# A change to a kernel

A Trainium2 kernel in Tile. Each change is traced through the code before it is run; then its result is given, and at the end why.

## The inputs

From the reference program:

~~~python
D_MODEL = 1024
BATCH = 1
SEQ = 512
DEPTH = 2
MLSTM_HEADS = 4
MLSTM_QK_DIM = 64
MLSTM_V_DIM = 128
MLSTM_QK_W = MLSTM_HEADS * MLSTM_QK_DIM
MLSTM_W = MLSTM_HEADS * MLSTM_V_DIM
MLSTM_CHUNK = 128
QK_CONV = 4
FORGET_BIAS = 3.0
ATTN_HEADS = 8
ATTN_KV_HEADS = 2
ATTN_HEAD_DIM = 64
ATTN_W = ATTN_HEADS * ATTN_HEAD_DIM
ATTN_KV_W = ATTN_KV_HEADS * ATTN_HEAD_DIM
WINDOW = 128
ROPE_THETA = 10000.0
MIX_W = MLSTM_W + ATTN_W
SPLITS = (MLSTM_QK_W, MLSTM_QK_W, MLSTM_W, MLSTM_W, 2 * MLSTM_HEADS, ATTN_W, ATTN_KV_W, ATTN_KV_W)
IN_W = sum(SPLITS)
D_FF = 2816
FFN_CONV = 3
EPS = 1e-6
GRID_W = 64
CTX_LEN = 256
D_MIX = D_MODEL
HEAD_DIM = 64
POOL_GROUPS = 4
POOL_WINDOWS = (2, 4, 8, 16)
POOL_DIM = D_MIX // 4
POOL_GROUP_DIM = POOL_DIM // POOL_GROUPS
NA_HEADS = (D_MIX - POOL_DIM) // 2 // HEAD_DIM
NA_DIM = NA_HEADS * HEAD_DIM
NA_KH = 8
NA_KW = 16
RET_HEADS = (D_MIX - POOL_DIM - NA_DIM) // HEAD_DIM
RET_DIM = RET_HEADS * HEAD_DIM
RET_CHUNK = 128
CONV_W = 3
def setup_inputs(seed=0):
    out = dict(first_inputs(seed))
    for name, value in second_inputs(seed + 1).items():
        if name != "x":
            out[name + "_2"] = value
    return out
def setup_inputs(seed=0):
    import zlib
    import numpy as np
    out = dict(_drawn_inputs(seed))
    spreads = {}
    factors = {'attn_sinks': 2.714,
     'b_mod_2': 3.808,
     'norm1_g_2': 8.0,
     'pool_scale_2': 8.0,
     'na_rpb_2': 31.717,
     'ret_decay_fwd_2': 3.651,
     'ret_decay_bwd_2': 3.618,
     'ret_gn_g_2': 8.0,
     'norm2_g_2': 8.0,
     'conv_b_2': 8.0,
     'final_g_2': 8.083}
    for name, (base, spread) in spreads.items():
        noise = np.random.default_rng([zlib.crc32(name.encode()), seed]).standard_normal(out[name].shape)
        drawn = base * np.exp(spread * noise) if base else spread * noise
        out[name] = __import__('jax').numpy.asarray(drawn.astype(out[name].dtype))
    for name, factor in factors.items():
        out[name] = (out[name] * factor).astype(out[name].dtype)
    return out
~~~

## The kernel

This version passes the check below. Parts that the changes do not touch are left out, as marked.

~~~python
import heapq
from contextlib import ExitStack
import numpy as np
import concourse.bass as bass
import concourse.tile as tile
from concourse import mybir
from concourse.masks import make_identity
from concourse._compat import with_exitstack
F32 = mybir.dt.float32
F32R = mybir.dt.float32r
AF = mybir.ActivationFunctionType
ALU = mybir.AluOpType
AX = mybir.AxisListType.X
P = 128
# ... lines 15 to 17 left out
NT = S // P
# ... lines 19 to 23 left out
D_SQ = 1080
D_RSQ = 990
D_TURN = 1575
D_EV = 1500
NW = 5
NRAW = 4
# ... lines 30 to 41 left out
Q = {"swa": 2600, "ctx": 612, "na": 1218, "ret": 6600, "mod": 19000, "mod0": 30000.0, "cn": 18000, "gates": 1750, "fill": 11520, "na1": 1600, "na2": 6253, "na3": 2116, "sw1": 1400, "sw2": 3135, "sw3": 1250, "cx1": 1080, "cx2": 2160, "cx3": 1557}
# ... lines 43 to 67 left out
def plan():
# ... lines 69 to 89 left out
    for l in range(2):
# ... lines 91 to 99 left out
        if l == 0:
            b2b(1, 1)
# ... lines 102 to 112 stand in the diff
            s = n.s
# ... lines 114 to 117 left out
    def start(n, i):
        s, nc = n.s, n.s.nc
# ... lines 120 to 137 stand in the diff
        ps = s.ax()
# ... lines 139 to 144 left out
        for j in range(0 if h and n.b is None else 4):
            k = h * 4 + j
            src = ps[:, j * P:(j + 1) * P]
            if n.b is None:
# ... lines 149 to 155 stand in the diff
        c = slice(i % 2 * P, i % 2 * P + P)
        if n.t == 512:
            dst = [(m, n.hh[:, i // 2, h * 4:h * 4 + 4, c], n.hl[:, i // 2, h * 4:h * 4 + 4, c])]
        else:
            dst = [(m[:, q * 2:q * 2 + 2, :], n.hh[h * 2 + q][:, :, c], n.hl[h * 2 + q][:, :, c]) for q in range(2)]
# ... lines 161 to 168 stand in the diff
                return n.hh[:, :, k, :], n.hl[:, :, k, :]
            return n.hh[:, c0 // 256, k, :], n.hl[:, c0 // 256, k, :]
        return n.hh[k // 2][:, k % 2, :], n.hl[k // 2][:, k % 2, :]
    def act(n):
        def act(k, t):
            h, lo = n.mov(k, t * P, 256)
            c = slice(t % 2 * P, t % 2 * P + P)
            return h[:, c], lo[:, c]
# ... lines 177 to 183 stand in the diff
        s.flip = 0
        s.now = 0.0
        s.heap = []
# ... lines 187 to 197 left out
        s.free = 4
        nc = s.nc
        s.xs = []
        for i in range(NT):
# ... lines 202 to 208 stand in the diff
                nc.sync.dma_start(s.xs[step], a["x"][step * P:(step + 1) * P])
            elif step == NT:
# ... lines 211 to 219 left out
        nc.vector.memset(s.mhalf, -0.5)
# ... lines 221 to 226 stand in the diff
            if callable(x):
                if t:
                    s.later(t, x)
                else:
                    x()
            else:
                t += x
    def when(s, cond, fn, step=400):
        if cond():
            fn()
        else:
            s.later(step, lambda: s.when(cond, fn, step))
# ... lines 239 to 245 left out
        ready = Q["mod0"]
# ... lines 247 to 270 left out
    def nm(s, p):
        s.uid += 1
        return f"{p}{s.uid}"
    def fix(s, shape, name, dt=F32):
        return s.sb.tile(shape, dt, tag=name, name=s.nm(name), bufs=1)
    def u(s, shape=(P, 512), dt=F32):
# ... lines 277 to 284 left out
    def tag(s, tag, shape, bufs, dt=F32):
        return s.sb.tile(list(shape), dt, tag=tag, name=s.nm(tag), bufs=bufs)
# ... lines 287 to 289 left out
    def done(s, held=None):
        if held is None:
            s.free += 1
# ... lines 293 to 301 stand in the diff
    def row(s, dst, key):
        o, n = ROW[key]
# ... lines 304 to 333 left out
        lo = s.tag("wl", [P, 1024], NW, F32R)
# ... lines 335 to 377 left out
    def split(s, src, shape, h=None, l=None):
# ... lines 379 to 384 left out
    def mm3(s, ps, a, b, first, last):
        (ah, al), (bh, bl) = a, b
        mm = s.nc.tensor.matmul
# ... lines 388 to 393 stand in the diff
            w = []
            for gi, n in enumerate(groups):
# ... lines 396 to 398 left out
                for c0 in range(0, n.t, step):
                    yield from s.until(lambda: n.done * P >= c0 + step)
                    c = slice(c0, c0 + step)
                    for j, (key, evs) in enumerate(some):
# ... lines 403 to 405 left out
                        for k in range(8):
                            kc = slice(k * P, (k + 1) * P)
# ... lines 408 to 414 stand in the diff
                            s.done(evs[gi](pss[j]))
        for n in groups:
            yield from s.until(lambda: n.done >= len(n.xs))
        for key, evs in items[len(some):]:
            wh, wl = s.load_w(key)
            for gi, n in enumerate(groups):
                t = n.t
                yield from s.until(lambda: s.free > 0)
                ps = s.mm()
                for k in range(8):
# ... lines 425 to 431 stand in the diff
    def b_tiles(s, keys, n, act, nt, ev, res=0, k0=0, pss=None, stop=True, ready=None):
        if pss is None:
            yield from s.until(lambda: s.free >= nt)
            pss = [s.mm() for _ in range(nt)]
        ns = 3 * n / 2.37
# ... lines 437 to 440 left out
        for i, key in enumerate(keys):
# ... lines 442 to 446 left out
            for j in range(2):
                k = k0 + 2 * i + j
                c = slice(j * n, (j + 1) * n)
# ... lines 450 to 456 stand in the diff
        for t in range(nt):
            if ready:
                yield from s.until(lambda: ready(t))
            for kk, wh, wl in w:
                for j in range(2):
# ... lines 462 to 468 stand in the diff
    def down(s, keys, act, ready, tiles, ev):
# ... lines 470 to 473 left out
        def part(n, k0, k1):
# ... lines 475 to 478 left out
            for k in range(k0, k1):
# ... lines 480 to 483 left out
# ... lines 484 to 490 stand in the diff
# ... lines 491 to 495 left out
    def rsq(s, ss, n, more=0.0):
# ... lines 497 to 500 left out
        nc.gpsimd.tensor_tensor(out=r, in0=e, in1=s.mhalf[:, :n], op=ALU.pow)
        return r
# ... lines 503 to 519 stand in the diff
        nc = s.nc
        items = []
        hold, share = {}, {}
        def ev(f, half, gi, ps):
# ... lines 524 to 535 left out
            def conv():
                for j, q in ((1, 1), (2, 0)) if causal else ((1, 0), (-1, 2)):
                    o, i = (slice(j, t), slice(0, t - j)) if j > 0 else (slice(0, t + j), slice(-j, t))
                    nc.vector.scalar_tensor_tensor(out=c[:, o], in0=ps[:, i], scalar=w[q], in1=c[:, o],
# ... lines 540 to 549 stand in the diff
            def out():
                h, lo = s.pack(2, t)
                nc.scalar.copy(h, c)
                nc.vector.tensor_sub(lo, c, h.bitcast(F32))
# ... lines 554 to 560 stand in the diff
                items.append(((up, (l, 2 * f + half)),
                              [lambda ps, f=f, half=half, gi=gi: ev(f, half, gi, ps) for gi in range(len(groups))]))
        return items
    def ffn(s, l, up, dn, taps, groups, causal, bias, make_sinks, parts, early=None):
# ... lines 565 to 589 left out
    def b1_sink(s, xs, gbc, after):
# ... lines 591 to 593 left out
        sq = [s.ti(2) for _ in range(nt)]
# ... lines 595 to 602 left out
        def last(half, t, ps):
# ... lines 604 to 613 left out
            def square():
                nc.scalar.activation(s.junk()[:, :512], y, AF.Square, scale=1.0 / 32.0,
                                     accum_out=sq[t][:, half:half + 1])
# ... lines 617 to 631 stand in the diff
        def add(half, t, ps, eng):
            x = xs[t]
            c = slice(half * 512, half * 512 + 512)
            o = s.u()
            nc.vector.tensor_mul(o, ps, gate[half])
            eng.tensor_add(x[:, c], x[:, c], o)
        def first(i, half, t, ps):
            add(half, t, ps, nc.gpsimd)
# ... lines 640 to 648 stand in the diff
        pss = [s.mm() for _ in range(nt)]
# ... lines 650 to 654 left out
        yield from s.b_tiles([(w, (l, 1, i)) for i in range(4)], 512, act, nt, lambda t, ps: last(1, t, ps), 4)
# ... lines 656 to 686 left out
        th = s.ti(16)
        nc.scalar.activation(th, cc, AF.Tanh, scale=0.5)
# ... lines 689 to 700 left out
        s.bias = []
# ... lines 702 to 706 left out
    def mod(s, l):
# ... lines 708 to 719 left out
        ps = s.ax()
# ... lines 721 to 738 left out
        for j in range(12):
            for half in range(2):
                for i in range(2):
# ... lines 742 to 744 left out
                    for e in range(2):
                        q = i * 2 + e
                        g = slice(q * 32, q * 32 + 32)
                        nc.tensor.matmul(ps[g, :], s.cpad[:, half * 4 + q, 22 - 2 * j:54 - 2 * j],
# ... lines 749 to 754 stand in the diff
# ... lines 755 to 759 left out
        for half in range(2):
# ... lines 761 to 768 left out
    def gates1(s, l, zg, got):
# ... lines 770 to 772 left out
        g3 = gt.rearrange("p (t h) -> p t h", h=8)
        nc.vector.tensor_add(g3, zg.rearrange("p (t h) -> p t h", h=8), gb[:, :].unsqueeze(1).to_broadcast([P, NT, 8]))
        lf = s.ti(16)
        lf3 = lf.rearrange("p (t h) -> p t h", h=4)
        tmp = s.ti(16)
        t3 = tmp.rearrange("p (t h) -> p t h", h=4)
        nc.scalar.activation(t3, g3[:, :, 4:], AF.Abs)
# ... lines 780 to 786 stand in the diff
        for src in (g3, lf3):
            ps = s.ax()
# ... lines 789 to 794 left out
        b, a, m, wi, ws, bm = [s.u((4, 512)) for _ in range(6)]
        mi = s.ti(NT + 1, 4)
        nc.vector.memset(mi[:, 0:1], 0.0)
        def chunk(c):
# ... lines 799 to 806 left out
            nc.vector.tensor_scalar(out=wi[:, cs], in0=m[:, cs], scalar1=-1.0, scalar2=mi[:, c:c + 1],
# ... lines 808 to 817 stand in the diff
                s.tr(ps[:, c * 4:c * 4 + 4], bm[:, c * P:(c + 1) * P])
                s.tr(ps[:, 16 + c * 4:16 + c * 4 + 4], a[:, c * P:(c + 1) * P])
# ... lines 820 to 825 left out
    def q_rope(s, t, z, qts):
        nc = s.nc
        x3 = z.rearrange("p (h d) -> p h d", d=64)
        ta = s.u((P, 8, 64))
        tb = s.u((P, 8, 64))
        zr = s.u()
# ... lines 832 to 834 left out
        def add():
            nc.vector.tensor_add(
                zr.rearrange("p (j g d) -> p g j d", j=4, g=2),
                ta.rearrange("p (g j) d -> p g j d", j=4),
                tb.rearrange("p (g j) d -> p g j d", j=4))
        def turn():
            ps = s.ax()
            for j in range(4):
                s.tr(ps[:, j * P:(j + 1) * P], zr[:, j * P:(j + 1) * P])
# ... lines 844 to 850 stand in the diff
# ... lines 851 to 854 left out
        ta = s.u((P, NT, 2, 64))
        tb = s.u((P, NT, 2, 64))
# ... lines 857 to 859 left out
        kt = s.u()
        st = {}
        def kturn():
            pk = s.ax()
# ... lines 864 to 870 stand in the diff
                st[n] = [None] * 4
# ... lines 872 to 878 stand in the diff
# ... lines 879 to 881 left out
        bs = []
# ... lines 883 to 891 left out
        def soft(g, ps):
# ... lines 893 to 908 left out
            def norm():
                nc.vector.tensor_add(den, den, es)
# ... lines 911 to 919 stand in the diff
                for i in range(2):
                    for c in range(nb):
                        s.tr(pt[:, (i * nb + c) * P:(i * nb + c + 1) * P], bs[g][:, i, c * P:(c + 1) * P])
                o = s.u()
                if g == 0:
                    nc.scalar.copy(o[:, :2 * ks], pt[:, :2 * ks])
                else:
# ... lines 927 to 933 stand in the diff
                for c in range(nb):
                    for i in range(2):
                        q = i * nb + c
                        s.mmc(po[:, j * P:(j + 1) * P], i, zv[:, k0 // P + c, j // 2 * 64:j // 2 * 64 + 64],
                              pts[j][:, q * P:(q + 1) * P], c == 0, c == nb - 1)
            outs[n] = s.split(po, (P, 512))
        score()
    def mlstm(s, gates, qk, vm, gs, outs):
        nc = s.nc
        en, wi, ws, (mh, ml), ac = gates
        wib, wsb, qw, kwt, pts = [None] * 2, [None] * 2, [None] * 2, [None] * 2, [None] * 4
        st = [s.tag("cst", [P, 129], 2) for _ in range(2)]
        def spread(hp):
            for src, dst in ((ws, wsb), (wi, wib)):
                ps = s.ax()
                s.mmf(ps, s.sel2[:, hp, :], src)
                w = s.u()
                nc.scalar.activation(w, ps, AF.Exp)
                dst[hp] = w
            kw = s.u()
            nc.vector.scalar_tensor_tensor(out=kw, in0=qk[2 + hp], scalar=0.125, in1=wsb[hp],
                                           op0=ALU.mult, op1=ALU.mult)
# ... lines 956 to 962 stand in the diff
                s.tr(ps[:, c * P:(c + 1) * P], kw[:, c * P:(c + 1) * P])
            kt = s.u()
            nc.scalar.copy(kt, ps)
            kwt[hp] = kt
# ... lines 967 to 978 left out
        def heads(hp):
            q, k = qk[hp], qk[2 + hp]
            ws = [decay(hp * 2 + i) for i in range(2)]
            pss = [s.ax() for _ in range(2)]
            for c in range(NT):
                cs = slice(c * P, (c + 1) * P)
                for i in range(2):
                    hs = slice(i * 64, i * 64 + 64)
                    s.mmf(pss[i][:, cs], k[hs, cs], q[hs, cs], ns=0.5)
            for i in range(2):
# ... lines 989 to 994 stand in the diff
            den = s.ti(4)
            n4 = num.rearrange("p (hp i e) -> p i hp e", hp=2, i=2)
# ... lines 997 to 1012 left out
            if c < NT - 1:
                for hp in range(2):
# ... lines 1015 to 1019 left out
                    if c == 0:
                        nc.vector.tensor_copy(st[hp], pc[:, :129])
                    else:
# ... lines 1023 to 1030 stand in the diff
            r = s.ti(4)
            nc.vector.reciprocal(r, t)
            sq = s.u()
            nc.scalar.activation(sq, num, AF.Square)
            ss = s.ti(4)
            nc.vector.reduce_sum(ss, sq.rearrange("p (h e) -> p h e", e=P), axis=AX)
            r2 = s.ti(4)
# ... lines 1038 to 1060 stand in the diff
        qts = [None] * NT
        vm = [None] * NT
        gs = [None] * NT
        got = {}
        def ev_qk(f, ps):
# ... lines 1066 to 1068 left out
            def tap(j):
                nc.vector.scalar_tensor_tensor(
                    out=c[:, j:], in0=ps[:, :S - j], scalar=s.v("qkw", l, (3 - j) * 4 + f), in1=c[:, j:],
                    op0=ALU.mult, op1=ALU.add)
            def sig():
                nc.scalar.activation(th, c, AF.Tanh, scale=0.5)
            def gate():
# ... lines 1076 to 1082 stand in the diff
                got["zk"] = s.u((P, NT, 2, 64))
                got["zv"] = s.u((P, NT, P))
                got["zg"] = s.ti(32)
            nc.scalar.copy(got["zk"][:, t].rearrange("p g d -> p (g d)"), ps[:, :P])
            nc.vector.tensor_copy(got["zv"][:, t, :], ps[:, P:2 * P])
            nc.vector.tensor_copy(got["zg"][:, t * 8:t * 8 + 8], ps[:, 2 * P:2 * P + 8])
# ... lines 1089 to 1095 stand in the diff
            nc.scalar.copy(v[:, :, :P], ps.rearrange("p (h e) -> p h e", e=P))
# ... lines 1097 to 1105 left out
        act = norm.act()
        yield from s.b_tiles([("w1q", (l, j)) for j in range(4)], 512, act, NT, ev_q, 4,
# ... lines 1108 to 1114 stand in the diff
        yield from s.b_tiles([("w1o", (l, j)) for j in range(4)], 512, act, NT, ev_o, 1)
        yield from s.until(lambda: "gates" in got)
# ... lines 1117 to 1125 left out
    def block1_ffn(s, l, xs, norm, after, early=None):
# ... lines 1127 to 1173 left out
        got = {}
# ... lines 1175 to 1178 left out
        got[key] = x
    def rotary(s, x, t, dst):
        nc = s.nc
        x4 = x.rearrange("p (h a u d) -> p h a u d", h=6, a=2, u=2)
        ta = s.u((P, 6, 64))
        tb = s.u((P, 6, 64))
# ... lines 1185 to 1189 left out
        nc.vector.tensor_mul(ta, x.rearrange("p (h d) -> p h d", d=64),
                             s.cos2[:, t:t + 1, :].to_broadcast([P, 6, 64]))
# ... lines 1192 to 1198 stand in the diff
        for j in range(2):
# ... lines 1200 to 1205 left out
        def prod():
# ... lines 1207 to 1211 left out
            if c + 1 in st:
                nc.scalar.copy(st[c + 1][f, :], ps[f, :384])
# ... lines 1214 to 1220 stand in the diff
        nc.gpsimd.memset(b[:, :8], 0.0)
# ... lines 1222 to 1224 left out
    def pool_mix(s, l, f, b, t, out):
# ... lines 1226 to 1251 left out
        def prod():
# ... lines 1253 to 1257 left out
            nc.scalar.activation(h[:, :t], ps[:, :t], AF.Copy, scale=sc)
# ... lines 1259 to 1265 stand in the diff
        nc.scalar.activation(g, ps[:, :384], AF.Tanh, scale=0.5)
# ... lines 1267 to 1269 left out
    def ret_chunk(s, c, rc, q, k, v, gate, st, outs):
        nc = s.nc
        hold = {}
        def turn():
# ... lines 1274 to 1282 left out
            for src in (k[c], q[c]):
                ps = s.ax()
                for p in range(3):
                    s.tr(ps[:, p * P:(p + 1) * P], src[:, p * P:(p + 1) * P])
# ... lines 1287 to 1293 stand in the diff
            for j in range(2):
# ... lines 1295 to 1307 left out
            for i in range(2):
# ... lines 1309 to 1315 stand in the diff
                o = py[:, h * 64:h * 64 + 64]
# ... lines 1317 to 1322 left out
            y = s.u((P, 6, 64))
# ... lines 1324 to 1340 stand in the diff
                s.tr(pt[:, p * P:(p + 1) * P], y2[:, p * P:(p + 1) * P])
            outs[c] = s.split(pt[:, :384], (P, 384))
        turn()
    def ctx_attn(s, q3, k3, v2, outs, pace):
        nc = s.nc
        hold = {}
# ... lines 1347 to 1356 left out
        def soft(t, h, ps):
# ... lines 1358 to 1362 left out
            def norm():
# ... lines 1364 to 1370 stand in the diff
                s.tr(pt[:, c * P:(c + 1) * P], p[:, c * P:(c + 1) * P])
            if h % 2 == 0:
                hold[t, h // 2] = s.u()
# ... lines 1374 to 1380 stand in the diff
                for i in range(2):
                    s.mmc(po[:, :P], i, v2[c][:, (j * 2 + i) * 64:(j * 2 + i) * 64 + 64],
                          o[:, i * 256 + c * P:i * 256 + (c + 1) * P], c == 0, c == 1)
            if t == 0:
                hold[j] = s.pack(2, 256)
            h, lo = hold[j]
            c = slice(t * P, (t + 1) * P)
            nc.scalar.copy(h[:, c], po[:, :P])
            nc.vector.tensor_sub(lo[:, c], po[:, :P], h[:, c].bitcast(F32))
            if t:
                outs[j] = (h, lo)
        pair(0)
    def neigh(s, l, p, q, k, vw, ck, cv2, outs, pace):
# ... lines 1394 to 1396 left out
        hold = {}
# ... lines 1398 to 1422 left out
        def soft(cb, i, ps, bias):
# ... lines 1424 to 1429 left out
            def norm():
                r = s.ti(1)
# ... lines 1432 to 1438 stand in the diff
                s.tr(pt[:, c * P:(c + 1) * P], b[:, c * P:(c + 1) * P])
            o = s.u()
            s.flip ^= 1
            if s.flip:
                nc.scalar.copy(o, pt)
            else:
# ... lines 1445 to 1451 stand in the diff
# ... lines 1452 to 1482 left out
    def feat(s, dst, i, t, scale=1.0):
# ... lines 1484 to 1499 left out
    def in_b(s, l, g, norm, ev, first=False):
        yield from s.b_tiles([("w2b", (l, g, j)) for j in range(4)], 384, norm.act(), norm.t // P, ev,
                             4 if first else 1, ready=(lambda t: norm.done > t) if first else None)
    def ctx_in(s, l, cs, norm, full, res, begin=None):
# ... lines 1504 to 1511 left out
        items = [(("w2a", (l, 5 + p)), ev_k(p)) for p in range(3)]
# ... lines 1513 to 1515 left out
        rk, rv, rq, gate = [None] * 2, [None] * 2, [None] * 2, [None] * 2
# ... lines 1517 to 1526 left out
        rc = s.ret_consts(l)
        fin = s.tag("fin", [P, 384], 1)
        f, b = slice(0, 64), slice(64, P)
        kv = []
        st = [s.u((P, 384)) for _ in range(2)]
# ... lines 1532 to 1562 left out
        gate = s.gate_bc(l, 1, 2)
# ... lines 1564 to 1566 left out
    def x_layer(s, l, xs, norm, res, mid, groups_of, sinks_of, parts):
        nc = s.nc
        ck3, cv2, fin = res["cx"]
        k3, v3, q3 = [None] * 3, [None] * 3, [None] * 3
        rk, rv, rq, gate = [None] * NT, [None] * NT, [None] * NT, [None] * NT
# ... lines 1572 to 1587 left out
        def ev_q(p):
            def ev(ps):
                q = s.u()
# ... lines 1591 to 1597 stand in the diff
                s.later(786, lambda: go(p))
                return
            s.neigh(l, p, q3[p], k3[p], v3[p], ck3[p], cv2, na, Q["na"])
            q3[p] = k3[p] = v3[p] = None
        items = []
# ... lines 1603 to 1609 left out
        rc = s.ret_consts(l)
        st = [s.u((P, 384)) for _ in range(NT)]
# ... lines 1612 to 1631 left out
        def chunk(c):
            s.ret_chunk(c, rc, rq, rk, rv, gate, st, ret)
            if c + 1 < NT:
                s.later(Q["ret"], lambda: chunk(c + 1))
# ... lines 1636 to 1638 left out
        norm2 = Norm(s, xs, *s.mcol(l, 0, 1))
# ... lines 1640 to 1644 left out
    def final(s, xs, out):
        nc = s.nc
        g = s.row2("final_g")
        sq = [s.ti(2) for _ in xs]
        def square(i, half):
            c = slice(half * 512, half * 512 + 512)
            nc.scalar.activation(s.junk()[:, :512], xs[i][:, c], AF.Square, scale=1.0 / 32.0,
                                 accum_out=sq[i][:, half:half + 1])
        def early(i):
            square(i, 0)
            nc.gpsimd.tensor_mul(xs[i][:, :512], xs[i][:, :512], g[0])
        def after(i):
            x = xs[i]
            square(i, 1)
            r = s.rsq(sq[i][:, 0:1], 1, sq[i][:, 1:2])
            nc.scalar.activation(x[:, :512], x[:, :512], AF.Copy, scale=r)
            nc.vector.scalar_tensor_tensor(out=x[:, 512:], in0=x[:, 512:], scalar=r, in1=g[1], op0=ALU.mult,
                                           op1=ALU.mult)
            for q, h in ((nc.scalar, 0), (nc.sync, 1)):
                c = slice(h * 512, h * 512 + 512)
                q.dma_start(out[i * P:(i + 1) * P, c], x[:, c])
        return after, early
# ... lines 1667 to 1745 left out
    for typ, cb in enumerate((0, 1, 3)):
        qc = cb * 16 + np.arange(16)
        kc = CB[cb][0] + np.arange(32)
        ws = np.clip(qc - 8, 0, 48)
# ... lines 1750 to 1757 left out
    def put(name, l, arr):
        a = arr.reshape(-1, P)
        vecs[:, VEC[name, l]:VEC[name, l] + a.shape[0]] = a.T
# ... lines 1761 to 1792 left out
    hold = {}
    cs = []
    def early():
        s.consts3()
        for i in range(2):
            x = s.tag("mraw", [P, D], NRAW)
            nc.sync.dma_start(x, a["ctx"][i * P:(i + 1) * P])
            cs.append(x)
        hold["c0"] = Norm(s, cs, *s.mcol(0, 1, 0))
        for t in range(2):
            s.later(1323 + 2032 * t, lambda t=t: hold["c0"].start(t))
    norm = Norm(s, xs, s.v("g_pre_mix", 0, 0, 8))
# ... lines 1805 to 1817 left out
    norm = Norm(s, xs, *s.mcol(0, 0, 0))
# ... lines 1819 to 1839 left out
def build(ctx: ExitStack, tc: tile.TileContext, a, out):
    s = Net(ctx, tc, a)
# ... lines 1842 to 1847 stand in the diff
# ... lines 1848 to 1852 left out
    aps = {
        k: nc.dram_tensor(f"in_{k}_dram", v.shape, mybir.dt.from_np(v.dtype), kind="ExternalInput").ap()
        for k, v in arrays.items()
    }
# ... lines 1857 to 1861 left out
~~~

## The check

Each version is built for the chip and then run in the instruction-level simulator with its race detector on. The run must end, and the outputs must be finite and agree with the reference within bounds. A version can fail by a data race, a semaphore race, a deadlock, NaN or inf, wrong values, a read of memory that it has not written, or a refusal by the build. The simulator fills memory that was never written with NaN and refuses most reads of bytes that still belong to an earlier tile. Tile gives a tile its slot at its first write; tiles of one tag take their slots in the order in which the code first writes them, while other ready work may be reordered; a deadlock over slots is found when the kernel is built. The race detector takes semaphore waits and drains, with what follows from them, as order. Queue order serves between TensorE's matmuls and transposes, except in the row-tile case below; on another engine it does not order a compute instruction's write after an earlier compute instruction's read, whatever the distance. It also counts as data races, when nothing orders them, two engines on one PSUM bank and 32-partition quadrant, reads included; two matmuls from different row tiles of one tiling mode into one bank and quadrant; and two Pool instructions in which different Q7 cores both read or both write the same 16 partitions, the cores being counted from each operand's start partition. A wait on an engine's compute instruction covers its earlier compute instructions. Most reads of SBUF or PSUM bytes last written under another tensor's name are refused, padding included.

## Change 1, to the kernel above

~~~diff
--- before.py
+++ after.py
@@ -102,11 +102,98 @@
             b2a(1, 5, 6, 7, 8, 9, 10)
             b2b(1, 2)
     return out
+class Clock:
+    def __init__(k):
+        k.free = {}
+        k.spans = {}
+        k.read = {}
+        k.base = {}
+    def span(k, ap):
+        steps = list(ap.ap)
+        stride = steps[0][0]
+        lo = ap.offset % stride if stride else ap.offset
+        return ap.tensor.name, lo, lo + sum(d * (n - 1) for d, n in steps[1:] if d > 0) + 1
+    def ready(k, *aps):
+        t = 0.0
+        for ap in aps:
+            name, lo, hi = k.span(ap)
+            t = max(t, k.base.get(name, 0.0))
+            for a, b, w in k.spans.get(name, ()):
+                if a < hi and lo < b and w > t:
+                    t = w
+        return t
+    def write(k, ap, t):
+        name, lo, hi = k.span(ap)
+        old = k.spans.get(name, [])
+        k.spans[name] = [x for x in old if x[0] < lo or x[1] > hi] + [(lo, hi, t)]
+    def op(k, eng, ns, outs, ins):
+        start = max(k.free.get(eng, 0.0), k.ready(*ins), *(k.base.get(o.tensor.name, 0.0) for o in outs))
+        k.free[eng] = start + ns
+        for o in outs:
+            k.write(o, start + ns + 60)
+        for i in ins:
+            n = i.tensor.name
+            k.read[n] = max(k.read.get(n, 0.0), start + ns + 60)
+        return start + ns
+def is_ap(x):
+    return hasattr(x, "tensor") and hasattr(x, "ap")
+def on_chip(x):
+    return not str(getattr(x, "space", "")).endswith(bass.MemoryType.DRAM)
+class Timed:
+    def __init__(e, k, eng, kind):
+        e.k, e.eng, e.kind = k, eng, kind
+    def cost(e, name, out, ins, kw):
+        n = max(x.free_size() for x in [out] + ins)
+        if e.kind == "DVE":
+            if name == "tensor_scalar" or (name == "tensor_copy" and n and bass.MemoryType.PSUM not in str(ins[0].space)):
+                return 150 + 0.7 * n
+            return 150 + 1.05 * n + (90 if kw.get("accum_out") is not None else 0)
+        if e.kind == "ACT":
+            t = 180 + 0.82 * n
+            if is_ap(kw.get("scale")) or is_ap(kw.get("bias")):
+                t += 100
+            return t + (190 if kw.get("accum_out") is not None else 0)
+        if kw.get("op") == ALU.pow:
+            return 470 + 180 * n
+        if name == "memset":
+            return 150 + 0.8 * n
+        return (150 + 1.75 * n) if name == "tensor_scalar" else (230 + 2.45 * n)
+    def __getattr__(e, name):
+        fn = getattr(e.eng, name)
+        def call(*args, **kw):
+            r = fn(*args, **kw)
+            aps = [x for x in args if is_ap(x)] + [x for y, x in kw.items() if is_ap(x)]
+            if name == "dma_start":
+                out, src = aps
+                size = 4.0
+                for x in out.shape:
+                    size *= x
+                if on_chip(out):
+                    t = max(e.k.now(), e.k.free.get("DMA", 0.0))
+                    e.k.free["DMA"] = t + size / 220.0
+                    e.k.write(out, t + 2000 + size / 220.0)
+                return r
+            out = kw.get("out", args[0] if args else None)
+            outs = [out] + [kw[x] for x in ("accum_out",) if kw.get(x) is not None]
+            ins = [x for x in aps if not any(x is o for o in outs)]
+            e.k.op(e.kind, e.cost(name, out, ins, kw), outs, ins)
+            return r
+        return call
+class Engines:
+    def __init__(n, nc, k):
+        n.nc = nc
+        n.vector = Timed(k, nc.vector, "DVE")
+        n.scalar = Timed(k, nc.scalar, "ACT")
+        n.gpsimd = Timed(k, nc.gpsimd, "POOL")
+        n.sync = Timed(k, nc.sync, "SP")
+        n.tensor = nc.tensor
+        n.k = k
 class Norm:
     def __init__(n, s, xs, gcol, bcol=None):
         n.s, n.xs, n.g, n.b = s, xs, gcol, bcol
         n.t = len(xs) * P
         n.done = 0
+        n.puts = [0] * len(xs)
         n.hh = n.hl = None
     def alloc(n):
         if n.hh is None:
@@ -120,18 +207,18 @@
         x = n.xs[i]
         ss = s.ti(1)
         nc.scalar.activation(s.junk(), x, AF.Square, scale=1.0 / 32.0, accum_out=ss)
-        s.later(D_SQ, lambda: n.root(i, ss))
+        s.after([ss], lambda: n.root(i, ss))
     def root(n, i, ss):
         r = n.s.rsq(ss, 1)
-        n.s.later(D_RSQ, lambda: n.scale(i, r))
+        n.s.after([r], lambda: n.scale(i, r))
     def scale(n, i, r):
         s, nc = n.s, n.s.nc
         x = n.xs[i]
         hn = [s.u(), s.u()]
         nc.vector.tensor_scalar(out=hn[0], in0=x[:, :512], scalar1=r, scalar2=None, op0=ALU.mult)
         nc.scalar.activation(hn[1], x[:, 512:], AF.Copy, scale=r)
-        s.later(D_TURN, lambda: n.turn(i, 0, hn))
-        s.later(D_TURN + 426, lambda: n.turn(i, 1, hn))
+        for h in range(2):
+            s.after([hn[h]], lambda h=h: n.turn(i, h, hn))
     def turn(n, i, h, hn):
         s, nc = n.s, n.s.nc
         n.alloc()
@@ -149,7 +236,7 @@
                 nc.scalar.activation(m[:, j, :], src, AF.Copy, scale=n.g[:, k:k + 1])
             else:
                 nc.scalar.activation(m[:, j, :], src, AF.Identity, scale=n.g[:, k:k + 1], bias=n.b[:, k:k + 1])
-        s.later(D_EV, lambda: n.put(i, h, m))
+        s.after([m], lambda: n.put(i, h, m))
     def put(n, i, h, m):
         nc = n.s.nc
         eng = nc.gpsimd if h else nc.vector
@@ -161,8 +248,8 @@
         for src, hi, lo in dst:
             nc.vector.tensor_copy(hi, src)
             eng.tensor_sub(lo, src, hi.bitcast(F32))
-        if h:
-            n.done += 1
+        n.puts[i] += 1
+        n.done = next((j for j, c in enumerate(n.puts) if c < 2), len(n.xs))
     def mov(n, k, c0, m):
         if n.t == 512:
             if m == 512:
@@ -177,7 +264,12 @@
         return act
 class Net:
     def __init__(s, ctx, tc, a):
-        s.tc, s.nc, s.a = tc, tc.nc, a
+        s.tc, s.a = tc, a
+        s.k = Clock()
+        s.k.now = lambda: s.now
+        s.nc = Engines(tc.nc, s.k)
+        s.axs = []
+        s.mms = []
         s.sb = ctx.enter_context(tc.tile_pool(name="sb", bufs=1))
         s.ps = ctx.enter_context(tc.tile_pool(name="ps", bufs=1, space=bass.MemoryType.PSUM))
         s.uid = 0
@@ -202,7 +294,7 @@
             x = s.fix([P, D], f"x{i}")
             s.xs.append(x)
         s.ident = s.fix([P, P], "ident")
-        make_identity(nc, s.ident)
+        make_identity(nc.nc, s.ident)
         s.vec = s.fix([P, NVEC], "vec")
         for step in map(int, START):
             if step < NT:
@@ -221,6 +313,16 @@
     def later(s, delay, fn):
         s.uid += 1
         heapq.heappush(s.heap, (s.now + delay, s.uid, fn))
+    def after(s, aps, fn, lag=0.0):
+        s.uid += 1
+        heapq.heappush(s.heap, (s.k.ready(*aps) + lag, s.uid, fn))
+    def pin(s, out, ins, ns):
+        t = max(s.now, s.k.ready(*ins), s.k.base.get(out.tensor.name, 0.0)) + ns
+        s.now = t
+        s.k.write(out, t + 150)
+        for i in ins:
+            n = i.tensor.name
+            s.k.read[n] = max(s.k.read.get(n, 0.0), t)
     def seq(s, *steps):
         t = 0
         for x in steps:
@@ -293,9 +395,16 @@
     def mm(s):
         s.free -= 1
         assert s.free >= 0
-        return s.ps.tile([P, 512], F32, tag="mm", name=s.nm("mm"), bufs=4)
+        return s.bank("mm", s.mms)
     def ax(s):
-        return s.ps.tile([P, 512], F32, tag="ax", name=s.nm("ax"), bufs=4)
+        return s.bank("ax", s.axs)
+    def bank(s, tag, old):
+        x = s.ps.tile([P, 512], F32, tag=tag, name=s.nm(tag), bufs=4)
+        if len(old) == 4:
+            i = min(range(4), key=lambda i: s.k.read.get(old[i], 0.0))
+            s.k.base[x.tensor.name] = s.k.read.get(old.pop(i), 0.0)
+        old.append(x.tensor.name)
+        return x
     def v(s, name, l, i, n=1):
         o = VEC[name, l] + i
         return s.vec[:, o:o + n]
@@ -388,6 +497,7 @@
         mm(ps, ah, bh, start=first, stop=False)
         mm(ps, ah, bl, start=False, stop=False)
         mm(ps, al, bh, start=False, stop=last)
+        s.pin(ps, (ah, al, bh, bl), 3 * (13 + 0.42 * bh.free_size()))
     def a_tiles(s, items, groups, lead=0):
         some = items[:lead]
         if some:
@@ -408,7 +518,7 @@
                             s.mm3(pss[j][:, c], (wh[:, kc], wl[:, kc]), n.mov(k, c0, step),
                                   k == 0, k == 7)
                             if k % 4 == 3:
-                                yield 12 * step / 2.37
+                                yield 0
                         if c0 + step == n.t:
                             if gi == len(groups) - 1:
                                 s.drop_w()
@@ -425,7 +535,7 @@
                     kc = slice(k * P, (k + 1) * P)
                     s.mm3(ps[:, :t], (wh[:, kc], wl[:, kc]), n.mov(k, 0, t), k == 0, k == 7)
                     if k % 2:
-                        yield 6 * t / 2.37
+                        yield 0
                 if gi == len(groups) - 1:
                     s.drop_w()
                 s.done(evs[gi](ps))
@@ -450,7 +560,7 @@
                 for t in range(nt):
                     s.mm3(pss[t][:, :n], act(k, t), (wh[:, c], wl[:, c]), k == 0, stop and k == last)
                     if t % 2:
-                        yield 2 * ns
+                        yield 0
             s.drop_w()
         if not stop:
             return
@@ -462,7 +572,7 @@
                     k = kk + j
                     c = slice(j * n, (j + 1) * n)
                     s.mm3(pss[t][:, :n], act(k, t), (wh[:, c], wl[:, c]), k == 0, k == last)
-                yield 2 * ns
+                yield 0
                 if t == nt - 1:
                     s.drop_w()
             s.done(ev(t, pss[t]))
@@ -484,7 +594,7 @@
                 yield from s.until(lambda: ready(k, g))
                 s.mm3(pss[n], act(k, g, t), (wh[:, c], wl[:, c]), k == 0, k == nk - 1)
                 if k % 2:
-                    yield 6 * 512 / 2.37
+                    yield 0
                     if n == len(tiles) - 1:
                         s.drop_w()
         for n, (g, t) in enumerate(tiles):
@@ -503,17 +613,14 @@
     def tr(s, out, in_):
         p = in_.shape[0]
         s.nc.tensor.transpose(out, in_, s.ident[:p, :p])
-        s.now += 110 if in_.shape[-1] > 64 else 60
+        s.pin(out, (in_,), 109)
     def mmf(s, out, l, r, start=True, stop=True, ns=1.0, **kw):
         s.nc.tensor.matmul(out, l, r, start=start, stop=stop, **kw)
-        n = 1
-        for d in r.shape[1:]:
-            n *= d
-        s.now += max(107, 1.667 * n) * ns
+        s.pin(out, (l, r), 2 * max(112, 30 + 0.78 * r.free_size()) * (0.6 if ns < 1 else 1))
     def mmc(s, out, i, l, r, start, stop):
         q = slice(i * 64, i * 64 + 64)
         s.nc.tensor.matmul(out[q], l, r, start=start, stop=stop, tile_position=(0, i * 64))
-        s.now += 107
+        s.pin(out[q], (l, r), 130)
     def scale(s, eng, x, r):
         eng.tensor_scalar(out=x, in0=x, scalar1=r, scalar2=1.0, op0=ALU.mult, op1=ALU.mult)
     def up_items(s, l, up, taps, groups, causal, bias, f0, f1, g):
@@ -540,10 +647,12 @@
                                                    op0=ALU.mult, op1=ALU.add)
                 s.done()
                 if half:
-                    nc.vector.tensor_mul(c, hold.pop((f, gi))[0], c)
-                    s.later(594, out)
+                    s.when(lambda: (f, gi) in hold, join)
                 else:
-                    s.later(1000, silu)
+                    s.after([c], silu)
+            def join():
+                nc.vector.tensor_mul(c, hold.pop((f, gi))[0], c)
+                s.after([c], out)
             def silu():
                 nc.scalar.activation(c, c, AF.Silu)
                 hold[f, gi] = (c,)
@@ -554,7 +663,7 @@
                 g[f, gi] = (h, lo)
             if half == 0 and t < 512:
                 share[f, gi] = cc
-            s.later(2041, conv)
+            s.after([c], conv)
             return True
         for f in range(f0, f1):
             for half in range(2):
@@ -617,15 +726,17 @@
                 nc.gpsimd.tensor_mul(y, y, gbc[half])
             def root():
                 r = s.rsq(sq[t][:, 0:1], 1, sq[t][:, 1:2])
-                s.later(D_RSQ, lambda: update(t, r))
-            s.seq(630, square, *([700, root] if half else []))
+                s.after([r], lambda: update(t, r))
+            s.after([y], square)
+            if half:
+                s.after([y], lambda: s.after([sq[t]], root))
         def update(t, r):
             x = xs[t]
             for h in range(2):
                 c = slice(h * 512, (h + 1) * 512)
                 nc.vector.scalar_tensor_tensor(out=x[:, c], in0=parts[h, t], scalar=r, in1=x[:, c],
                                                op0=ALU.mult, op1=ALU.add)
-            s.later(1080, lambda: after(t))
+            s.after([x], lambda: after(t))
         return first, last
     def b2_sink(s, xs, gate, after, early=None):
         nc = s.nc
@@ -640,9 +751,9 @@
         def last(half, t, ps):
             add(half, t, ps, nc.vector if half else nc.gpsimd)
             if half:
-                s.later(640, lambda: after(t))
+                s.after([xs[t]], lambda: after(t))
             elif early:
-                s.later(1773, lambda: early(t))
+                s.after([xs[t][:, :512]], lambda: early(t))
         return first, last
     def w_out(s, w, l, act, nt, sink, lead, ready):
         yield from s.until(lambda: s.free >= nt)
@@ -749,6 +860,7 @@
                                          raws[n][:, e * 512:e * 512 + 512],
                                          start=j == 0 and half == 0, stop=j == 11 and half == 1,
                                          tile_position=(0, q * 32))
+                s.now += 500
                 yield 853
         s.later(840, keep)
     def mcol(s, l, w, i):
@@ -780,7 +892,7 @@
         nc.scalar.activation(tmp, tmp, AF.Exp, scale=-1.0)
         nc.scalar.activation(tmp, tmp, AF.Ln, bias=s.one)
         nc.vector.scalar_tensor_tensor(out=lf3, in0=g3[:, :, 4:], scalar=0.0, in1=t3, op0=ALU.min, op1=ALU.subtract)
-        s.later(6930, lambda: s.gates2(g3, lf3, got))
+        s.after([lf], lambda: s.gates2(g3, lf3, got))
     def gates2(s, g3, lf3, got):
         nc = s.nc
         rows = []
@@ -808,10 +920,10 @@
                                     op0=ALU.mult, op1=ALU.add)
             nc.vector.tensor_scalar(out=ws[:, cs], in0=a[:, cs], scalar1=m[:, last], scalar2=None, op0=ALU.subtract)
             if c < NT - 1:
-                s.later(735, lambda: chunk(c + 1))
+                s.after([ws[:, cs]], lambda: chunk(c + 1))
             else:
                 nc.vector.tensor_add(bm, b, m)
-                s.later(655, fin)
+                s.after([bm], fin)
         def fin():
             ps = s.ax()
             for c in range(NT):
@@ -844,7 +956,7 @@
             qt = s.u()
             nc.scalar.activation(qt, ps, AF.Copy, scale=0.125)
             qts[t] = qt
-        s.seq(970, add, 2772, turn)
+        s.after([ta, tb], lambda: (add(), s.after([zr], turn)))
     def swa(s, l, qts, zk, zv, outs, pace):
         nc = s.nc
         sk = s.sm("sinks", l)
@@ -864,7 +976,7 @@
             for t in range(NT):
                 s.tr(pk[:, t * P:(t + 1) * P], ta[:, t].rearrange("p g d -> p (g d)"))
             nc.scalar.copy(kt, pk)
-            s.later(1260, lambda: s.when(lambda: qts[0] is not None, lambda: bank(0)))
+            s.after([kt], lambda: s.when(lambda: qts[0] is not None, lambda: bank(0)))
         def bank(b):
             n, jp = b // 2, b % 2
             if jp == 0:
@@ -872,7 +984,7 @@
             s.swa_pair(n, jp, st[n], qts[n], kt, zv, sk, nsk, outs)
             if b < 7:
                 s.later(2 * pace, lambda: bank(b + 1))
-        s.seq(806, lambda: nc.vector.tensor_add(ta, ta, tb), 900, kturn)
+        s.after([ta, tb], lambda: (nc.vector.tensor_add(ta, ta, tb), s.after([ta], kturn)))
     def swa_pair(s, n, jp, pts, qt, kt, zv, sk, nsk, outs):
         nc = s.nc
         k0 = max(n - 1, 0) * P
@@ -911,9 +1023,7 @@
                 nc.vector.reciprocal(r, den)
                 s.scale(nc.vector, b[:, 0, :ks], r[:, 0:1])
                 s.scale(nc.gpsimd, b[:, 1, :ks], r[:, 1:2])
-            s.later(Q["sw1"] + 1300 * g, norm)
-            if g:
-                s.later(Q["sw1"] + 1300 + Q["sw2"], turn)
+            s.after([den, es], lambda: (norm(), s.after(bs, turn) if g else None))
         def turn():
             for g in range(2):
                 pt = s.ax()
@@ -927,7 +1037,7 @@
                     nc.vector.tensor_copy(o[:, :2 * ks], pt[:, :2 * ks])
                 pts[g * 2 + jp] = o
             if jp:
-                s.later(Q["sw3"], value)
+                s.after(pts, value)
         def value():
             po = s.ax()
             for j in range(4):
@@ -956,7 +1066,7 @@
             q = s.u()
             nc.gpsimd.tensor_mul(q, qk[hp], wib[hp])
             qw[hp] = q
-            s.later(1584, lambda: kturn(hp, kw))
+            s.after([kw], lambda: kturn(hp, kw))
         def kturn(hp, kw):
             ps = s.ax()
             for c in range(NT):
@@ -989,6 +1099,10 @@
                 nc.vector.scalar_tensor_tensor(out=ws[i], in0=pss[i], scalar=0.125, in1=ws[i], op0=ALU.mult,
                                                op1=ALU.mult)
                 pts[hp * 2 + i] = ws[i]
+            if hp == 0:
+                s.after(ws, lambda: heads(1))
+            else:
+                s.after(ws, lambda: s.when(lambda: None not in kwt, lambda: s.after(pts + kwt + qw, lambda: products(0))))
         def products(c):
             cs = slice(c * P, (c + 1) * P)
             num = s.u()
@@ -1023,8 +1137,8 @@
                         d = wib[hp][:, c * P + P - 1:(c + 1) * P]
                         nc.vector.scalar_tensor_tensor(out=st[hp], in0=st[hp], scalar=d, in1=pc[:, :129],
                                                        op0=ALU.mult, op1=ALU.add)
-                s.later(1750, lambda: products(c + 1))
-            s.later(1200, lambda: norm1(c, num, den))
+                s.after(st + [num], lambda: products(c + 1))
+            s.after([num, den], lambda: norm1(c, num, den))
         def norm1(c, num, den):
             t = s.ti(4)
             nc.vector.tensor_tensor(out=t, in0=den, in1=en[:, c * 4:c * 4 + 4], op=ALU.max)
@@ -1038,23 +1152,20 @@
             nc.vector.tensor_mul(r2, r, r)
             nc.vector.scalar_tensor_tensor(out=r2, in0=ss, scalar=1.0 / P, in1=r2, op0=ALU.mult, op1=ALU.mult)
             sc = s.rsq(r2, 4)
-            s.later(2000, lambda: norm2(c, num, sc, r))
+            s.after([sc], lambda: norm2(c, num, sc, r))
         def norm2(c, num, sc, r):
             nc.vector.tensor_mul(sc, sc, r)
             n3 = num.rearrange("p (h e) -> p h e", e=P)
             nc.vector.tensor_mul(n3, n3, sc[:, :].unsqueeze(2).to_broadcast([P, 4, P]))
             nc.vector.tensor_mul(num, num, gs[c])
-            s.later(2812, lambda: turn(c, num))
+            s.after([num], lambda: turn(c, num))
         def turn(c, num):
             ps = s.ax()
             for h in range(4):
                 s.tr(ps[:, h * P:(h + 1) * P], num[:, h * P:(h + 1) * P])
             outs[c] = s.split(ps, (P, 512))
-        for i in range(2):
-            s.later(3564 * i, lambda i=i: spread(i))
-        for hp in range(2):
-            s.later(7622 + 2816 * hp, lambda hp=hp: heads(hp))
-        s.later(2156 + 4 * 2750 + 742, lambda: products(0))
+        spread(0)
+        s.after([wib[0]], lambda: (spread(1), s.after([wib[1]], lambda: heads(0))))
     def block1_mix(s, l, xs, norm, after):
         nc = s.nc
         qk = [None] * 4
@@ -1076,7 +1187,7 @@
                 nc.vector.tensor_scalar(out=th, in0=th, scalar1=0.5, scalar2=0.5, op0=ALU.mult, op1=ALU.add)
                 nc.gpsimd.tensor_mul(c, c, th)
                 qk[f] = c
-            s.seq(510, lambda: tap(1), 693, lambda: tap(2), 991, lambda: tap(3), 0, s.done, 1250, sig, 1212, gate)
+            s.after([c], lambda: (tap(1), tap(2), tap(3), s.done(), s.after([c], lambda: (sig(), s.after([th], gate)))))
             return True
         def ev_g(t, ps):
             if t == 0:
@@ -1089,7 +1200,7 @@
         def ev_q(t, ps):
             o = s.u()
             nc.scalar.copy(o, ps)
-            s.later(146, lambda: s.q_rope(t, o, qts))
+            s.after([o], lambda: s.q_rope(t, o, qts))
         def ev_v(t, ps):
             v = s.u((P, 4, 129))
             nc.gpsimd.memset(v[:, :, P:], 1.0)
@@ -1108,7 +1219,7 @@
                              ready=lambda t: norm.done > t)
         yield from s.b_tiles([("w1g", (l, j)) for j in range(4)], 264, act, NT, ev_g, 1)
         aout, mout = [None] * NT, [None] * NT
-        s.later(Q["gates"], lambda: s.gates1(l, got["zg"], got))
+        s.after([got["zg"]], lambda: s.gates1(l, got["zg"], got))
         s.swa(l, qts, got["zk"], got["zv"], aout, Q["swa"])
         yield from s.a_tiles([(("w1a", (l, f)), [lambda ps, f=f: ev_qk(f, ps)]) for f in range(4)], [norm])
         yield from s.b_tiles([("w1v", (l, j)) for j in range(4)], 512, act, NT, ev_v, 1)
@@ -1192,7 +1303,7 @@
         def add():
             nc.vector.tensor_add(ta, ta, tb)
             dst[t] = ta.rearrange("p h d -> p (h d)")
-        s.later(1050, add)
+        s.after([ta, tb], add)
     def ret_kv(s, rc, k, v, st, c, done):
         nc = s.nc
         kds = []
@@ -1214,7 +1325,7 @@
             if c - 1 in st:
                 nc.vector.tensor_copy(st[c - 1][b, :], ps[b, :384])
             done.append(c)
-        s.later(3878, prod)
+        s.after(kds + [v], prod)
     def pool_pad(s, ps, t):
         nc = s.nc
         b = s.u((P, 528))
@@ -1259,7 +1370,7 @@
             nc.vector.scalar_tensor_tensor(out=lo[:, :t], in0=ps[:, :t], scalar=sc, in1=h[:, :t].bitcast(F32),
                                            op0=ALU.mult, op1=ALU.subtract)
             out[f] = (h, lo)
-        s.later(11000 if t == 512 else 9000, prod)
+        s.after([d], prod)
     def ret_gate1(s, ps, gn):
         nc = s.nc
         g = s.u((P, 384))
@@ -1287,7 +1398,7 @@
                 o = s.u((P, 384))
                 nc.vector.tensor_copy(o, ps[:, :384])
                 tr.append(o)
-            s.later(2025, lambda: dturn(qds, tr))
+            s.after(qds + tr, lambda: s.when(lambda: len(rc[4]) == 6, lambda: dturn(qds, tr)))
         def dturn(qds, tr):
             assert len(rc[4]) == 6
             qts = []
@@ -1309,7 +1420,7 @@
                 pt = s.u((P, 3, P))
                 nc.vector.tensor_mul(pt, pss[i][:, :384].rearrange("p (h t) -> p h t", t=P), rc[3][i])
                 pts.append(pt)
-            s.later(900, lambda: out(pts, qts))
+            s.after(pts + qts + [st[c]], lambda: out(pts, qts))
         def out(pts, qds):
             py = s.ax()
             for h in range(6):
@@ -1324,17 +1435,17 @@
             nc.vector.tensor_sub(y, y3, mu[:, :].unsqueeze(2).to_broadcast([P, 6, 64]))
             sq = s.u((P, 6, 64))
             nc.scalar.activation(sq, y, AF.Square, scale=0.125)
-            s.later(2750, lambda: s.when(lambda: gate[c] is not None, lambda: norm(y, sq)))
+            s.after([sq], lambda: s.when(lambda: gate[c] is not None, lambda: norm(y, sq)))
         def norm(y, sq):
             var = s.ti(6)
             nc.vector.reduce_sum(var, sq, axis=AX)
             r = s.rsq(var, 6)
             y2 = y.rearrange("p h e -> p (h e)")
             nc.vector.tensor_mul(y2, y2, gate[c])
-            s.later(1248, lambda: scale(y, r))
+            s.after([r, y], lambda: scale(y, r))
         def scale(y, r):
             nc.vector.tensor_mul(y, y, r[:, :].unsqueeze(2).to_broadcast([P, 6, 64]))
-            s.later(5099, lambda: final(y.rearrange("p h e -> p (h e)")))
+            s.after([y], lambda: final(y.rearrange("p h e -> p (h e)")))
         def final(y2):
             pt = s.ax()
             for p in range(3):
@@ -1364,7 +1475,7 @@
                 r = s.ti(1)
                 nc.vector.reciprocal(r, den)
                 s.scale(nc.gpsimd, p, r)
-            s.seq(Q["cx1"] + 400 * (h % 2), norm, Q["cx2"], lambda: turn(t, h, p))
+            s.after([den], lambda: (norm(), s.after([p], lambda: turn(t, h, p))))
         def turn(t, h, p):
             pt = s.ax()
             for c in range(2):
@@ -1374,7 +1485,7 @@
             o = hold[t, h // 2]
             nc.vector.tensor_copy(o[:, h % 2 * 256:h % 2 * 256 + 256], pt[:, :256])
             if h % 2:
-                s.later(Q["cx3"], lambda: value(t, h // 2, o))
+                s.after([o], lambda: value(t, h // 2, o))
         def value(t, j, o):
             po = s.ax()
             for c in range(2):
@@ -1432,7 +1543,7 @@
                 nc.vector.reciprocal(r, den)
                 s.scale(nc.vector, b[:, :320], r)
                 s.scale(nc.gpsimd, b[:, 320:], r)
-            s.seq(Q["na1"] + 700 * i, norm, Q["na2"], lambda: turn(cb, i, b))
+            s.after([den], lambda: (norm(), s.after([b], lambda: turn(cb, i, b))))
         def turn(cb, i, b):
             pt = s.ax()
             for c in range(4):
@@ -1445,7 +1556,7 @@
                 nc.vector.tensor_copy(o, pt)
             hold[cb, i, 0] = o
             if i:
-                s.later(Q["na3"], lambda: value(cb))
+                s.after([hold[cb, 0, 0], hold[cb, 1, 0]], lambda: value(cb))
         def value(cb):
             po = s.ax()
             o = [hold.pop((cb, i, 0)) for i in range(2)]
@@ -1591,7 +1702,7 @@
                 nc.scalar.activation(q.rearrange("p (b r c) -> p r b c", b=4, c=16),
                                      ps.rearrange("p (r b c) -> p r b c", b=4, c=16), AF.Copy, scale=0.125)
                 q3[p] = q
-                s.later(2051, lambda: go(p))
+                s.after([q], lambda: go(p))
             return [ev]
         def go(p):
             if p and na[p - 1] is None:
@@ -1842,6 +1953,7 @@
     with tc.manual_schedule():
         s.later(T_C, s.consts1)
         s.run(program(s, s.xs, out), [s.mod(0), s.mod(1)])
+        print("END", s.now, s.k.free)
         while s.heap:
             s.now = max(s.now, s.heap[0][0])
             s.due()
~~~

### Trace

1. Inventory, in diff order.
- New `Clock`, `Timed` and `Engines`: a Python time model that wraps `nc.vector/scalar/gpsimd/sync`. Each call is forwarded once through `r = fn(*args, **kw)`.
- `Norm`: fixed delays become `s.after([...])`; `puts` counts halves.
- `Net`: `axs`, `mms`, `after`, `pin`, `bank`. Tags `mm` and `ax` keep `[P, 512]` F32 and `bufs=4`.
- `mm3`, `tr`, `mmf`, `mmc` advance `s.now` through `pin`; weight loops yield 0.
- `up_items`, `b1_sink`, `b2_sink`, `mod`, `gates1/2`, `q_rope`, `swa`, `swa_pair`, `mlstm`, `block1_mix`, `rotary`, `ret_kv`, `pool_mix`, `ret_chunk`, `ctx_attn`, `neigh` and `ev_q` trigger on estimated readiness.
- `build`: one `print`.

2. Does any instruction's operand change? The wrapper passes arguments through and returns `r`. No shape, dtype, engine or matmul flag changes. `tr` still transposes through `s.ident`, and `mmc` keeps `tile_position=(0, i * 64)`. TensorE still writes PSUM, and no GpSimd call gains a PSUM operand. What changes is the order in which instructions are emitted. Tile derives the semaphores from that order, so a wrong time estimate alone cannot make a race. It could make a Python step read a `None`, read a tile before its writer is emitted, or form a slot cycle.

3. Wrapper typing. `bass.MemoryType.PSUM not in str(...)` needs a string constant; `.endswith(bass.MemoryType.DRAM)` needs the same. Whether tiles carry `free_size` and `space` stands in no printed line. `make_identity(nc.nc, s.ident)` takes the real object. `dma_start` unpacks exactly two access patterns; every printed call passes two.

4. PSUM banks. There are 4 `mm` and 4 `ax` tiles at 2 KiB per partition: 4 × 2048 + 4 × 2048 = 16384 bytes, all 8 banks, as before. In `bank`, the fifth tile picks `min` of `k.read`; a tile with no recorded read scores 0.0. Is that a premature reuse? It only sets `k.base`, which is an estimate; the tile itself comes from `s.ps.tile`. `s.free` still guards `mm`, since `mm()` decrements it and `done` raises it.

5. `Norm`. For i=0, `turn(0,0)` and `turn(0,1)` are released separately by `hn[0]` (DVE) and `hn[1]` (ACT), so half 1 may be put first. With the old `if h: n.done += 1`, that would announce a half-written block. Now `puts[0]` becomes 1, and `next(j for c < 2)` gives 0; after the second put it is 2 and `done` is 1. For the last block, `puts` is [2,2,2,2] and the default `len(xs)` gives 4. Both put orders are safe, because `puts` counts both halves and `n.alloc()` runs in either turn.

6. `up_items`. Half 1 used `hold.pop((f, gi))` unconditionally. It now waits by `s.when(lambda: (f, gi) in hold, join)`, and `silu` fills the key. `s.done()` comes after both conv taps have read `ps`, so the bank count stays true. `f`, `gi` and `c` are local to the `ev` call, so no late binding occurs.

7. `b1_sink`. `root` needs both columns of `sq[t]`. For half 1, `s.after([y], square)` is pushed first and the nested lambda second, with the same time and a higher `uid`. `square` therefore runs first, and `root` goes on the heap only then. In the FFN, half 0's `y` passes the same engines earlier, so its time is no larger. `parts[h, t]` for both halves precede `update`.

8. `b2_sink` with `final`. `early(t)` multiplies `xs[t][:, :512]` in place and writes `sq[:,0:1]`; `after(t)` reads both. The key of `after` is ready(`xs[t]`), whose spans include the first half, so it is at least early's key, with a later `uid`. The order holds for t=0 and t=3.

9. `swa_pair`. `s.after(pts, value)` would fail on a `None` if the jp=1 turn ran before the jp=0 turn. Bank b+1 is pushed `2 * pace` = 5200 later. The scales go through DVE and Pool, whose modelled `free` times only grow. Hence ready(`bs`) for jp=0 is not above that for jp=1, and four entries exist at `value`. Banks 0, 3 and 7 give the same relation.

10. `neigh` and `ctx_attn`. `turn(cb,1)` reads `hold[cb, 0, 0]`. The `den` times rise with i, `norm` runs in that order, and `b` is scaled on DVE and Pool with rising times. In `ctx_attn`, h=1 needs `hold[t, 0]` from h=0; `p` is scaled on Pool alone, so it rises too. `value(1,j)` needs `hold[j]` from t=0, which the same monotone order supplies.

11. `mlstm`. `spread(0)` runs at once, then `spread(1)` and `heads(0)`. `heads(0)` launches `heads(1)`, and that waits `None not in kwt` before `products(0)`. At that point `pts` has 4 entries, and `kwt` and `qw` have 2 each. For c=0 `st[hp]` is written before `s.after(st + [num], ...)`; c=1 and c=2 follow; c=3 pushes only `norm1`. Inside `heads`, the local `ws` list shadows the gate tile, which is intended. Whether `qk[2]` exists at entry depends on whether the callbacks of `ev_qk` have run before `mlstm` is called.

12. `ret_chunk`. `assert len(rc[4]) == 6` is now shielded by `s.when`. `out` reads `st[c]`; an unwritten tile would give ready 0.0, so the state must have been emitted before the chunk. For `x_layer` that gate lies in lines 1612 to 1631, left out. `ret_kv`'s `prod` now follows `kds + [v]` instead of a fixed 3878 and still appends to `done`.

13. Slot cycles. Earlier triggers could widen or narrow the live set of `u` tiles, whose count is left out. Triggers now follow data readiness, and each consumer is issued after its producer. `mod` still holds one `ax` bank through its yields, leaving three; `heads` takes four, one in each `decay` and then two, and reads them all in the same callback, and `gates2` and `kturn` use one at a time. No cycle appears in the printed lines.

14. Weighing. The change reorders emission only. The places where reordering could break meaning carry guards: `puts`, the `hold` test, the `kwt` test and the `rc[4]` test. The riskiest new access is `s.after(pts, value)` and the reads behind it, closed by the monotone engine times through `k.free[eng] = start + ns`. The residual risks are a slot deadlock from the changed order, then an unwritten `st[c]`. The forecast is a pass with moderate confidence.

Verdict before the run: it passes the check (chance of passing: 64 in 100).

### Result

The version passed the check.

## Why change 1 passed

A near version read memory that it had not written, or went out of bounds:

~~~text
RuntimeError: Attempt to read data for sbuf tensor nh761_2219 (id: 428) accessed memory that's potentially conflicting with
  - nh112_211 (line 387, id: 75)
~~~

From that version to this one:

~~~diff
--- before.py
+++ after.py
@@ -194,4 +194,5 @@
         n.t = len(xs) * P
         n.done = 0
+        n.puts = [0] * len(xs)
         n.hh = n.hl = None
     def alloc(n):
@@ -248,6 +249,6 @@
             nc.vector.tensor_copy(hi, src)
             eng.tensor_sub(lo, src, hi.bitcast(F32))
-        if h:
-            n.done += 1
+        n.puts[i] += 1
+        n.done = next((j for j, c in enumerate(n.puts) if c < 2), len(n.xs))
     def mov(n, k, c0, m):
         if n.t == 512:
~~~

The weakest place is `Norm`. Each half's `turn` is now released by its own `hn[h]`: half 0 is scaled on VectorE, half 1 on ScalarE, and each half's `put` follows from its own `m`. So half 1 of a block can be put first. The readers start on `n.done`, for instance `n.done * P >= c0 + step`, and their matmuls read `hh` and `hl` for all 8 k slices, four of which come from each half.

`n.puts[i] += 1` and the `next(...)` line keep this right: `done` is the number of leading blocks with both halves put. A finished later block cannot stand in for an unfinished earlier one.

The near version still had `if h: n.done += 1`. It announced a block on half 1 alone, so a matmul could be emitted before half 0's `tensor_copy` and `tensor_sub`. With no earlier writer in emission order there was nothing to depend on. The message fits: a read of `nh761_2219` found bytes belonging to the older `nh112_211`. That the early reader was a matmul on the unput half is likely, since the message names tiles and not the reading instruction. The rule that a read of another tensor's bytes is refused comes from the check and the message; the counting rule comes from the code.

On a chip. No chip run of this version is shown, and a pass in the simulator leaves that open.

The trace in hindsight. The forecast was right, and step 5 decided it: it found the half-written block and the count that closes it. Step 4: "It only sets `k.base`" is inexact, since the same lines also run `old.pop(i)` and `old.append`; the conclusion stands, as the tile comes from `s.ps.tile`. Step 14: "The places where reordering could break meaning carry guards" is false for `s.after(pts, value)`, `b2_sink` and `neigh`, which rest on modelled times and the heap's order by them, with no guard, as steps 8 to 10 say. Step 1 lists `mod` among the functions that now trigger on estimated readiness; its only change is `s.now += 500`, and it keeps `s.later(840, keep)`. Step 14 also ranks `pts` as riskiest, whereas the near run failed on an `nh` tile. Steps 3, 11, 12 and 13 leaned on left-out lines; the pass settles the wrapper's typing, the slot deadlock, `qk[2]` and `st[c]` for this build.

To carry over. When fixed delays give way to separate readiness triggers for two halves of one tile, check that the counter its readers wait on counts both halves of every leading block, since Tile can only order a read after a write already emitted.
